# A change to a kernel

A Trainium2 kernel in raw Bass. Each change is traced through the code before it is run; then its result is given, and at the end why.

## The inputs

From the reference program:

~~~python
D_MODEL = 1024
BATCH = 1
SEQ = 512
DEPTH = 2
LRU_WIDTH = D_MODEL
LRU_BLOCKS = 8
LRU_BLOCK = LRU_WIDTH // LRU_BLOCKS
CONV_WIDTH = 4
LRU_C = 8.0
FOX_HEADS = 16
FOX_HEAD_DIM = D_MODEL // FOX_HEADS
FOX_WIDTH = FOX_HEADS * FOX_HEAD_DIM
FOX_BLOCK = 128
MLSTM_HEADS = 8
MLSTM_HEAD_DIM = D_MODEL // MLSTM_HEADS
MLSTM_WIDTH = MLSTM_HEADS * MLSTM_HEAD_DIM
MLSTM_CHUNK = 64
N_BRANCHES = 3
PEER_HEADS = 8
PEER_TOPK = 16
N_KEYS = 128
N_EXPERTS = N_KEYS * N_KEYS
PEER_QDIM = 256
PEER_HALF = PEER_QDIM // 2
PEER_BLOCK = 64
NORM_EPS = 1e-6
IN_SIZES = (LRU_WIDTH, 3 * FOX_WIDTH, FOX_HEADS, 3 * MLSTM_WIDTH, 2 * MLSTM_HEADS, MLSTM_WIDTH, N_BRANCHES * D_MODEL)
IN_COLS = LRU_WIDTH + 3 * FOX_WIDTH + FOX_HEADS + 3 * MLSTM_WIDTH + 2 * MLSTM_HEADS + MLSTM_WIDTH + N_BRANCHES * D_MODEL
kernel_name = 'hybrid_rglru_fox_mlstm_peer'
~~~

The reference program's inputs, by name, type and shape:

~~~text
x: float32 [1, 512, 1024]
norm1_w: float32 [2, 1024]
w_in: float32 [2, 1024, 11296]
lru_conv_w: float32 [2, 4, 1024]
lru_conv_b: float32 [2, 1024]
lru_wa: float32 [2, 8, 128, 128]
lru_ba: float32 [2, 1024]
lru_wx: float32 [2, 8, 128, 128]
lru_bx: float32 [2, 1024]
lru_lambda: float32 [2, 1024]
fox_fgate_b: float32 [2, 16]
mlstm_igate_b: float32 [2, 8]
mlstm_fgate_b: float32 [2, 8]
mlstm_norm_w: float32 [2, 1024]
merge_gate_b: float32 [2, 3072]
w_br_lru: float32 [2, 1024, 1024]
w_br_fox: float32 [2, 1024, 1024]
w_br_mlstm: float32 [2, 1024, 1024]
w_out: float32 [2, 1024, 1024]
norm2_w: float32 [2, 1024]
peer_wq: float32 [2, 1024, 2048]
peer_subkeys1: float32 [2, 128, 128]
peer_subkeys2: float32 [2, 128, 128]
peer_u: float32 [2, 16384, 1024]
peer_v: float32 [2, 16384, 1024]
final_norm_w: float32 [1024]
~~~

## The kernel

This version passes the check below. Parts that the changes do not touch are left out, as marked.

~~~python
from contextlib import ExitStack
from itertools import chain
import concourse.bass as bass
from concourse import mybir
import numpy as np
F32 = mybir.dt.float32
F32R = mybir.dt.float32r
I32 = mybir.dt.int32
U32 = mybir.dt.uint32
ALU = mybir.AluOpType
ACT = mybir.ActivationFunctionType
AX = mybir.AxisListType
ds = bass.ds
P = 128
SEQ = 512
# ... lines 16 to 20 left out
FOX_H, FOX_D = 16, 64
ML_H, ML_D = 8, 128
# ... lines 23 to 34 left out
NROW = ML_H + FOX_H
# ... lines 36 to 40 left out
NCHUNK = N_KEYS
# ... lines 42 to 45 left out
KEPT = 2
SPILLED = NCHUNK // 4 - KEPT
# ... lines 48 to 76 left out
class Count:
    def __init__(self, sem, plan, credit=0):
        self.sem, self.plan, self.credit, self.start = sem, plan, credit, {}
        n = 0
        for phase, (iters, per) in plan.items():
            self.start[phase] = n
            n += iters * per
        self.total = n
    def at(self, L, phase, i, n):
        return L * self.total + i * self.plan[phase][1] + (self.start[phase] + n + self.credit)
# ... lines 87 to 120 left out
def build(nc, x_in, w_stream, w_lru, pvec, nrows, fnorm, u_tab, v_tab, out):
    g_spill = nc.dram_tensor("g_spill", (NCHUNK // 4, P, 4 * ND), F32).ap()
    w_spill = nc.dram_tensor("w_spill", (NB, P, NCHUNK * WB), F32).ap()
    with ExitStack() as ctx:
        def sb(name, shape, dt=F32):
            return ctx.enter_context(nc.sbuf_tensor(name, shape, dt))
        def sem(name):
            return ctx.enter_context(nc.semaphore(name))
        bank = [ctx.enter_context(nc.psum_tensor(f"bank{b}", [P, SEQ], F32)) for b in range(2)]
# ... lines 130 to 133 left out
        vg = sb("vg", [P, 2 * KC, SEQ])
        hn_at = nc.sbuf_base
        hn = sb("hn", [P, TT, D])
        big_at = nc.sbuf_base
        big = sb("big", [P, 2 * KC, SEQ])
        att_at = nc.sbuf_base
        att = sb("att", [P, 8192])
# ... lines 141 to 143 left out
        x = sb("x", [P, TT, D])
# ... lines 145 to 150 left out
        xT = sb("xT", [P, KC, SEQ], F32R)
        junk = nc.alloc_sbuf_tensor_at("junk", [P, KC, SEQ], F32, offset=xT_at)
        w_hi = [sb(f"w_hi{b}", [P, D], F32R) for b in range(2)]
        w_lo = [sb(f"w_lo{b}", [P, D], F32R) for b in range(2)]
        ring = [sb(f"ring{s}", [P, D]) for s in range(4)]
        pv = sb("pv", [P, PV_KEPT])
        nwb = sb("nwb", [P, D])
        yT = big[:, 0:KC, :]
        merged = big[:, KC:2 * KC, :]
        bflat = big[:, :, :].rearrange("p a n -> p (a n)")
# ... lines 161 to 171 stand in the diff
        iota_i = sb("iota_i", [P, TOPK], I32)
        iota_f = sb("iota_f", [P, TOPK])
        stat = sb("stat", [P, 6, TT])
        nwc = sb("nwc", [P, 2, KC])
        hb = sb("hb", [P, 5 * KC])
        nsp = sb("nsp", [P, KC])
        hnw = sb("hnw", [P, KC])
        lp = sb("lp", [P, 3, KC])
        first_expert = sb("first_expert", [P, 1])
        iota_k = sb("iota_k", [P, N_KEYS])
        iota_ki = sb("iota_ki", [P, N_KEYS], I32)
        rows = og[0:NROW, 0:5, :]
        cum = og[0:NROW, 5, :]
        g_row = og[0:ML_H, 6, :]
        G_row = og[0:ML_H, 7, :]
# ... lines 187 to 194 stand in the diff
        f_row = floor[0:NROW, 0, :]
        i_row = floor[0:ML_H, 1, :]
        pickw = floor[:, 0, 0:P]
        lruw = att[:, 6656:6656 + 8 * P].rearrange("p (s g n) -> p s g n", s=4, g=2)
        wgate = att[:, 7680:7680 + KC * GATES]
        gt = [att[:, 6656 + j * SEQ:6656 + (j + 1) * SEQ] for j in range(2)]
        mtmp = att[:, 7680:7680 + SEQ]
# ... lines 202 to 205 left out
        TH = qk
        sc = att[:, 0:1024].rearrange("p (a n) -> p a n", a=2)
        pr = att[:, 1024:2048].rearrange("p (a n) -> p a n", a=2)
        pT = att[:, 2048:3072].rearrange("p (a n) -> p a n", a=2)
        cb = att[:, 3072:4096].rearrange("p (a n) -> p a n", a=2)
        ytok = att[:, 4096:4608].rearrange("p (t n) -> p t n", t=TT)
        nmax, rsum, rinv = (floor[:, 0, 16 * n:16 * n + 16] for n in range(3))
        E = att[:, 0:4096].rearrange("p (a s n) -> p a s n", a=2, s=4)
        gb = att[:, 4096:4608]
        gdm = att[:, 4608:5120].rearrange("p (s n) -> p s n", s=4)
        em = att[:, 5120:6144].rearrange("p (a n) -> p a n", a=2)
        hh = att[:, 6144:7168].rearrange("p (a n) -> p a n", a=2)
        sq = att[:, 7168:8192].rearrange("p (a n) -> p a n", a=2)
# ... lines 219 to 232 left out
        tv = att[:, 2048:2176].rearrange("p (h n) -> p h n", h=PEER_H)
        pick = att[:, 2432:2816].rearrange("p (a k) -> p a k", a=3)
        e1, e2, wts = (pick[:, n, :] for n in range(3))
        wts_s = att[:, 2816:2944]
        actv = att[:, 2944:3072]
        gact = att[:, 3072:3200]
        coef = att[:, 3200:3328]
        ssum = att[:, 3328:3336]
        posu = att[:, 3336:3464].bitcast(U32)
        vflat = vg[:, :, :].rearrange("p a n -> p (a n)")
        wst_at = [vflat[:, 4096:8192], att[:, 4096:8192]]
# ... lines 244 to 246 left out
        hot = [qk[:, 2 * b:2 * b + 2, :].rearrange("p z (t n) -> p z t n", n=N_KEYS) for b in range(2)]
# ... lines 248 to 254 left out
        gin = [qk[:, :, :].rearrange("p a n -> p (a n)")[:, 0:4 * ND].rearrange("p (s n) -> p s n", s=4),
               bflat[:, 0:4 * ND].rearrange("p (s n) -> p s n", s=4)]
        cf = [att[:, n * ND:(n + 1) * ND] for n in range(2)]
# ... lines 258 to 262 left out
        def dcol(buf, at):
            return buf[:, ds(at, 1)]
        subk = pcol("sub", 0, 2 * P).rearrange("p (a n) -> p a n", a=2)
        x_loaded = sem("x_loaded")
        fnw_loaded = sem("fnw_loaded")
        consts_ready = sem("consts_ready")
        pool_step = sem("pool_step")
        params_ready = sem("params_ready")
        wgate_ready = sem("wgate_ready")
        nw_loaded = sem("nw_loaded")
        lruw_ready = sem("lruw_ready")
        w_ready = [sem(f"w_ready{s}") for s in range(4)]
        proj_done = sem("proj_done")
        g_ready = [sem(f"g_ready{q}") for q in range(NG)]
        g_stored = [sem(f"g_stored{s}") for s in range(4)]
# ... lines 278 to 286 left out
        drained_sem = [sem(f"drained{b}") for b in range(8)]
        drained = [Count(drained_sem[s], {p: (n, 1) for p, n in DRAINS.items()}, 1) for s in range(4)]
        work = [dict(N1=(1, 1), G=(1, int(b == 0)), LRU=(2, 2), COLS=(1, int(b == 3)),
                     FQ=(4, (8, 8, 16, 22)[b]), MQ=(4, (4, 4, 6, 6)[b]), N2=(1, 1), WQ=(4, 1),
# ... lines 291 to 314 left out
        y_hi_ready = Count(sem("y_hi_ready"), dict(LRU=(2, 1), FQ=(4, 2), MQ=(4, 1), MC=(4, 1)))
        y_lo_ready = Count(sem("y_lo_ready"), dict(LRU=(1, 2), FQ=(4, 1), MQ=(4, 1), MC=(4, 1)))
# ... lines 317 to 324 left out
        la_ready = Count(sem("la_ready"), dict(LRU=(2, 1)))
        ea_ready = Count(sem("ea_ready"), dict(LRU=(2, 2)))
        q_ready = Count(sem("q_ready"), dict(LRU=(2, 1)))
# ... lines 328 to 334 stand in the diff
        gdm_ready = Count(sem("gdm_ready"), dict(MQ=(4, 2)))
        dec_ready = Count(sem("dec_ready"), dict(MQ=(4, 8)))
        wts_ready = Count(sem("wts_ready"), dict(MQ=(4, 8)))
# ... lines 338 to 358 left out
        dve_step = Count(sem("dve_step"), dict(
            P=(1, 17), GE=(1, 1), LRU=(1, 32), G=(1, 22), FQ=(4, 16), MQ=(4, 6),
            WQ=(3, 82)))
# ... lines 362 to 365 left out
        def stand(eng):
            eng.sem_inc(waits_taken, 1)
# ... lines 368 to 379 left out
        def drnd(L, phase, i):
            return L * NDRAIN + i + DRAIN0[phase]
# ... lines 382 to 389 left out
        def _(sp):
# ... lines 391 to 416 left out
            def store_gelu(L, i, s):
                sp.wait_ge(drained_sem[s], drnd(L, "UE", i) + 2)
                sp.dma_start(g_spill[ds(i, 1), :, s * ND:(s + 1) * ND].rearrange("o p n -> (o p) n"), gst[s])\
                    .then_inc(g_stored[s], 16)
# ... lines 421 to 423 left out
            def load_weights(i, q):
                sp.dma_start(win[q].rearrange("p b i t -> p b (i t)"),
                             w_spill[0:NB - 1, :, ds(4 * WB * i, 4 * WB)].rearrange("b p n -> p b n")).then_inc(w_loaded[q], 16)
            with sp.Fori(0, DEPTH) as L:
# ... lines 428 to 480 left out
                for s in range(2, 4):
                    sp.wait_ge(proj_done, slots_done(L, "VE", 1, s - 3))
                    load_value(L, SPILLED + 1, s)
                for s in range(4):
                    sp.wait_ge(g_stored[s], 16 * SPILLED * (L + 1) + 16)
                stand(sp)
# ... lines 487 to 506 left out
        def _(pool):
            nc.gpsimd.memset(ident[:, :], 0.0).then_inc(pool_step, 1)
            nc.gpsimd.memset(mask_q[:, :], 0.0).then_inc(pool_step, 1)
            nc.gpsimd.memset(mask_k[:, :], 0.0).then_inc(pool_step, 1)
            nc.gpsimd.memset(ones[:, :], 1.0).then_inc(pool_step, 1)
# ... lines 512 to 518 stand in the diff
                                    base=0, pattern=[[-1, P]], channel_multiplier=1).then_inc(consts_ready, 1)
            nc.gpsimd.affine_select(out=mask_k[:, :], in_=mask_k[:, :], compare_op=ALU.is_ge, fill=-NEG,
                                    base=0, pattern=[[1, P]], channel_multiplier=-1).then_inc(consts_ready, 1)
# ... lines 522 to 531 stand in the diff
                stand(pool)
                nc.gpsimd.indirect_dma_start(
                    out=grow[n % NG], out_offset=None, in_=table,
# ... lines 535 to 544 left out
            def split_parts(b, src, n, L, ph, i, k):
                stand(pool)
                nc.gpsimd.tensor_tensor(w_hi[b][:, 0:n], src, ones[:, 0:1].to_broadcast([P, n]), ALU.mult)\
# ... lines 548 to 557 left out
                    pool.wait_ge(proj_done, slots_done(L, ph, i, s - 1))
                    split_parts(s % 2, ring[s][:, :], D, L, ph, i, s)
            def split_rounds(L, ph):
                with pool.Fori(0, ROUNDS[ph]) as i:
                    split_round(L, ph, i)
            with pool.Fori(0, DEPTH) as L:
                pool.wait_ge(wgate_ready, 16 * L + 16)
                pool.wait_ge(proj_done, slots_done(L, "LRU", 0, 0))
                split_parts(1, wgate, KC * GATES, L, "G", 0, 0)
                split_round(L, "LRU", 0, (0,))
                pool.wait_ge(filled[4].sem, filled[4].at(L, "G", 0, 1))
                stand(pool)
# ... lines 570 to 577 stand in the diff
                forget_rows(0)
                split_rounds(L, "FV")
                split_rounds(L, "MA")
                with pool.Fori(0, 3) as i:
                    split_round(L, "FQ", i)
                    pool.wait_ge(filled[7].sem, filled[7].at(L, "FQ", i, LAST_C + 1))
                    stand(pool)
                    forget_rows(i + 1)
                split_rounds(L, "MV")
# ... lines 587 to 594 stand in the diff
                stand(pool)
                gate_rows(0)
                split_round(L, "MQ", 0, (2, 3))
                for i in range(1, 4):
                    pool.wait_ge(filled[6].sem, sums(filled, L, f"G{i - 1}1"))
                    pool.wait_ge(filled[7].sem, sums(filled, L, f"M{i - 1}1"))
                    stand(pool)
# ... lines 602 to 627 left out
        def _(pe):
            for b in range(8):
                pe.sem_inc(drained_sem[b], 1)
            pe.wait_ge(consts_ready, 5)
# ... lines 632 to 679 left out
            def project(L, ph, i, s, x, order=None):
                pe.wait_ge(split_ready.sem, split_ready.at(L, ph, i, s + 1))
                pe.wait_ge(drained_sem[s], drnd(L, ph, i) + 1)
# ... lines 683 to 685 left out
            def project_beside(L, ph, i, x, step, slots=range(4)):
                for s in slots:
                    pe.wait_ge(split_ready.sem, split_ready.at(L, ph, i, s + 1))
                    pe.wait_ge(drained_sem[s], drnd(L, ph, i) + 1)
# ... lines 690 to 698 left out
            def tokens_beside(L, ph, i, hi, lo, step):
                for s in range(4):
                    pe.wait_ge(split_ready.sem, split_ready.at(L, ph, i, s + 1))
                    n = 0
                    for t in range(TT):
                        if s == 0:
                            pe.wait_ge(drained_sem[t], drnd(L, ph, i) + 1)
# ... lines 706 to 716 left out
            def project_tokens(L, ph, i, hi, lo):
                for s in range(4):
# ... lines 719 to 721 left out
                    for t in range(TT):
                        if s == 0:
                            pe.wait_ge(drained_sem[t], drnd(L, ph, i) + 1)
# ... lines 725 to 748 left out
            with pe.Fori(0, DEPTH) as L:
# ... lines 750 to 754 left out
                def gate_products(i, slots=range(4)):
                    pe.wait_ge(lruw_ready, 32 * L + (16 * i + 16))
                    for s in slots:
                        pe.wait_ge(drained_sem[s], drnd(L, "LRU", i) + 2)
# ... lines 759 to 776 left out
                merge(L, "MA", y_hi_lru, ("LRU", 0, 2))
                pe.wait_ge(rows_ready.sem, rows_ready.at(L, "G", 0, 3))
                fill_wait(7, L, "COLS", 0, 0)
                stand(pe)
                for t in range(TT):
                    mm = nc.tensor.transpose(bank[7][:, t * ML_H:(t + 1) * ML_H], g_row[:, t * P:(t + 1) * P],
# ... lines 783 to 789 stand in the diff
                        beside = tokens_beside(L, "MV", 0, of_tile(xT), xl_of_tile, 2)
                    pe.wait_ge(sel_ready.sem, sel_ready.at(L, "FQ", i, 1))
                    n6 = n7 = 0
                    for (kind, u), dense in zip(fox_steps(), fox_beside()):
                        t, h = u % 4, u // 4
                        b = 4 + u % 2
# ... lines 796 to 802 stand in the diff
                        elif kind == "S":
                            pp, hp = h // 2, h % 2
                            if u in (0, 8):
# ... lines 806 to 814 stand in the diff
                            fill_wait(6, L, "FQ", i, n6)
                            for kb in range(t + 1):
                                mm = nc.tensor.transpose(bank[6][:, kb * P:(kb + 1) * P],
                                                         pr[:, u % 2, kb * P:(kb + 1) * P], ident[:, :])
                            mm.then_inc(filled[6].sem, 1)
                            n6 += 1
                        elif kind == "V":
                            pe.wait_ge(drained_sem[6], drained[6].at(L, "FQ", i, u + 1))
                            fill_wait(7, L, "FQ", i, n7)
                            for kb in range(t + 1):
                                mm = nc.tensor.matmul(bank[7][:, 0:FOX_D], pT[:, u % 2, kb * P:(kb + 1) * P],
                                                      v_sb[:, kb, ds(4 * FOX_D * i + FOX_D * h, FOX_D)],
# ... lines 827 to 829 left out
                        else:
                            fill_wait(7, L, "FQ", i, n7)
                            for tt in range(TT):
                                mm = nc.tensor.transpose(bank[7][:, tt * P:(tt + 1) * P], ytok[:, tt, :], ident[:, :])
# ... lines 834 to 839 left out
                merge(L, "MB", y_hi, ("FQ", 3, 1))
# ... lines 841 to 844 left out
                    pe.wait_ge(drained_sem[FILL[name]], sums(drained, L, name) - 1)
                def spread(i, p):
                    def one(name, at):
# ... lines 848 to 854 stand in the diff
                def scores_of(i, p):
                    for s in (2 * p, 2 * p + 1):
                        pe.wait_ge(drained_sem[s], drnd(L, "MQ", i) + 2)
                    for s in range(TT):
                        b = 4 + s % 2
                        fill_wait(b, L, "MQ", i, 2 * p + s // 2)
                        nc.tensor.matmul(bank[b][:, 0:SEQ - s * P], qk[:, 2 * p + 1, s * P:(s + 1) * P],
                                         qk[:, 2 * p, s * P:SEQ], start=True, stop=True)\
# ... lines 863 to 870 left out
                                pe.wait_ge(wts_ready.sem, wts_ready.at(L, "MQ", i, 4 * p + s + 1))
# ... lines 872 to 877 left out
                    pe.wait_ge(ready.sem, ready.at(L, "MQ", i, p + 1))
                    sum_wait(name)
                    nc.tensor.matmul(bank[b][:, :], inv[:, :], src[:, p, :], start=True, stop=True)\
                        .then_inc(filled[b].sem, 1)
# ... lines 882 to 888 stand in the diff
                for i in range(4):
                    if i < 3:
                        beside = project_beside(L, "MQ", i + 1, x_parts(xl_mix), 6)
# ... lines 892 to 902 left out
                    dense()
                    mean(i, 0, f"h{i}0", hh, h_ready)
# ... lines 905 to 911 stand in the diff
                    mean(i, 1, f"h{i}1", hh, h_ready)
                    dense()
# ... lines 914 to 923 left out
                def last_heads():
                    def terms(s, chunks):
                        parts = y_parts(y_hi)
                        for c in chunks:
                            for w, part in ((w_hi, 0), (w_lo, 0), (w_hi, 1)):
                                mm = nc.tensor.matmul(bank[s][:, :], w[s % 2][:, c * P:(c + 1) * P], parts(c)[part],
                                                      start=(c == 0 and w is w_hi and part == 0), stop=(c == KC - 1 and part == 1))
                        return mm
                    pe.wait_ge(y_lo_ready.sem, y_lo_ready.at(L, "MQ", 2, 1))
                    for s in range(2, 4):
                        pe.wait_ge(split_ready.sem, split_ready.at(L, "MC", 0, s + 1))
                        pe.wait_ge(drained_sem[s], drnd(L, "MC", 0) + 1)
                        terms(s, range(KC - 2))
                    pe.wait_ge(y_lo_ready.sem, y_lo_ready.at(L, "MQ", 3, 1))
                    for s in range(2, 4):
                        terms(s, (KC - 2,))
                    pe.wait_ge(y7_lo_ready.sem, y7_lo_ready.at(L, "MQ", 0, 1))
# ... lines 941 to 943 left out
                stand(pe)
# ... lines 945 to 954 left out
                with pe.Fori(0, 4) as i:
                    for s in range(4):
                        project(L, "WQ", i, s, query_parts, (0, 2, 4, 6, 1, 3, 5, 7) if s == 0 else None)
                    for s in range(4):
                        pe.wait_ge(drained_sem[s], drnd(L, "WQ", i) + 2)
# ... lines 960 to 966 left out
                def experts(i, s):
                    pe.wait_ge(hi_done.sem, hi_done.at(L, "UE", i, s + 1))
                    pe.wait_ge(drained_sem[(s + 2) % 4], drnd(L, "UE", i) + 1 + s // 2)
# ... lines 970 to 979 left out
                for s in range(2):
                    pe.wait_ge(drained_sem[s], drnd(L, "UE", 0) + 1)
# ... lines 982 to 1011 left out
                for s in range(4):
                    pe.wait_ge(drained_sem[s], drnd(L, "ACC", 0) + 1)
# ... lines 1014 to 1034 left out
                def last_values(i, s):
# ... lines 1036 to 1038 left out
                    for t in range(DENSE):
                        cols = slice(t * P, t * P + P)
                        terms = ((ch, w_hi), (cl, w_hi), (ch, w_lo))
                        for n, (cc, w) in enumerate(terms):
# ... lines 1043 to 1051 left out
                stand(pe)
# ... lines 1053 to 1056 left out
                    expert_values(last, s, False, False)
                last_values(last, 3)
        @block.scalar
        def _(act):
            act.sem_inc(prob_ready.sem, 2)
            act.wait_ge(x_loaded, 16)
            for stored in g_stored + w_stored:
                act.sem_inc(stored, 16)
            def square_half(t, h):
                nc.scalar.activation(junk[:, 2 * t + h, :], x[:, t, h * SEQ:(h + 1) * SEQ], ACT.Square, scale=D ** -0.5,
                                     accum_out=stat[:, 4 + h, t:t + 1]).then_inc(square_done.sem, 1)
# ... lines 1068 to 1071 left out
            def token_factors(L, ph, there):
# ... lines 1073 to 1076 left out
                for k, t in enumerate(TILES[ph]):
# ... lines 1078 to 1082 left out
            def values_there(L):
                def wait(t):
                    for b in ((4, 5), (6, 7), (0, 1), (2, 3))[t]:
                        act.wait_ge(drained_sem[b], drained[b].at(L, "N1", 0, 0))
                    stand(act)
                return wait
            def evac_norm(L, ph):
                act.wait_ge(nwc_loaded, 80 * L + 80)
                for c, b in enumerate(TURN_BANK[ph]):
                    act.wait_ge(xt_filled.sem, xt_filled.at(L, ph, 0, c + 1))
                    nc.scalar.activation(xT[:, c, :], bank[b][:, :], ACT.Copy, scale=nwc[:, int(ph == "N2"), c:c + 1])\
# ... lines 1094 to 1096 left out
            def values(L, ph, i):
                proj_wait(L, ph, i, 3)
                for t in range(TT):
                    nc.scalar.copy(v_sb[:, t, i * SEQ:(i + 1) * SEQ], bank[t][:, :]).then_inc(drained_sem[t], 1)
            def lru_high(L, i):
                act.wait_ge(lru_done.sem, lru_done.at(L, "LRU", i, 1))
                nc.scalar.copy(y_hi_lru[:, 4 * i:4 * i + 4, :], yT[:, 4 * i:4 * i + 4, :]).then_inc(y_hi_ready.sem, 1)
            def gate(L, ph, branch, i, j):
                proj_wait(L, ph, i, j)
                act.wait_ge(drained_sem[2 + j], drnd(L, ph, i) + 1)
                nc.scalar.activation(gt[j], bank[j][:, :], ACT.Tanh, scale=0.5,
                                     bias=dcol(hb, 2 * i + (2 * KC + branch * KC + j)))\
                    .then_inc(drained_sem[j], 1)
            def merge_gates(L, ph, branch, begun=0):
                with act.Fori(begun, 4) as i:
                    for j in range(2):
                        gate(L, ph, branch, i, j)
                    if ph == "MC":
                        act.wait_ge(merged_ready.sem, merged_ready.at(L, "MC", i, 2))
                        nc.scalar.copy(m_hi[:, ds(2 * i, 2), :], merged[:, ds(2 * i, 2), :]).then_inc(y_hi_ready.sem, 1)
            with act.Fori(0, DEPTH) as L:
                act.wait_ge(layer_done.sem, layer_done.at(L, "L", 0, 0))
# ... lines 1119 to 1132 left out
                def exponential(ph, tile):
                    act.wait_ge(zexp_in.sem, zexp_in.at(L, ph, 0, 1))
                    nc.scalar.activation(tile, tile, ACT.Exp).then_inc(zexp_out.sem, 1)
# ... lines 1136 to 1144 stand in the diff
                    nc.scalar.activation(xc[i][:, s, :], bank[s][:, :], ACT.Identity, scale=pcol("conv_w", (CONV - 1) * KC + k),
                                         bias=pcol("conv_b", k)).then_inc(tap_ready.sem, 1)
                def lru_gates(i, slots):
                    for s in slots:
                        for g in range(2):
                            b = 4 + 2 * (s % 2) + g
                            act.wait_ge(filled[b].sem, filled[b].at(L, "LRU", i, s // 2 + 1))
                            nc.scalar.activation((TI[i] if g else R)[:, s, :], bank[b][:, :], ACT.Tanh, scale=0.5,
# ... lines 1153 to 1162 left out
                def decay_root(i):
                    act.wait_ge(q_ready.sem, q_ready.at(L, "LRU", i, 1))
                    nc.scalar.activation(TH[:, :, :], TH[:, :, :], ACT.Sqrt, scale=-0.25).then_inc(sq_ready.sem, 1)
# ... lines 1166 to 1198 left out
                for i in range(4):
                    n7 = beside = 0
                    todo = []
                    for (kind, u), dense in zip(fox_steps(), fox_beside()):
# ... lines 1203 to 1206 left out
                        if kind == "C":
                            act.wait_ge(filled[7].sem, filled[7].at(L, "FQ", i, n7 + 1))
                            nc.scalar.copy(cb[:, u % 2, :], bank[7][:, :]).then_inc(drained_sem[7], 1)
                            n7 += 1
                        if kind == "T":
                            act.wait_ge(filled[6].sem, filled[6].at(L, "FQ", i, u + 1))
                            nc.scalar.copy(pT[:, u % 2, 0:n], bank[6][:, 0:n]).then_inc(drained_sem[6], 1)
                        if kind == "V":
                            act.wait_ge(filled[7].sem, filled[7].at(L, "FQ", i, n7 + 1))
                            act.wait_ge(rinv_ready.sem, rinv_ready.at(L, "FQ", i, u + 1))
# ... lines 1217 to 1220 left out
                        if kind == "Y":
                            act.wait_ge(filled[7].sem, filled[7].at(L, "FQ", i, n7 + 1))
                            nc.scalar.copy(yT[:, 2 * i + u, :], bank[7][:, :]).then_inc(drained_sem[7], 1)
                            n7 += 1
                            act.wait_ge(drained_sem[7], drained[7].at(L, "FQ", i, n7))
                            nc.scalar.copy(y_hi[:, ds(2 * i + u, 1), :], yT[:, ds(2 * i + u, 1), :])\
                                .then_inc(y_hi_ready.sem, 1)
                        if todo and (kind == "V" or (kind == "T" and u == 0) or (kind == "S" and u < 2)):
                            e = todo.pop(0)
                            ne = (e % 4 + 1) * P
                            act.wait_ge(srow_ready.sem, srow_ready.at(L, "FQ", i, e + 1))
# ... lines 1232 to 1252 left out
                def decay_row(i, p):
                    act.wait_ge(filled[6].sem, sums(filled, L, f"G{i}{p}"))
                    if p:
                        act.wait_ge(dec_ready.sem, dec_ready.at(L, "MQ", i, TT))
                    nc.scalar.copy(gb, bank[6][:, :]).then_inc(drained_sem[6], 1)
                def decays(i, p):
                    act.wait_ge(drained_sem[6], sums(drained, L, f"G{i}{p}"))
                    act.wait_ge(gdm_ready.sem, gdm_ready.at(L, "MQ", i, p + 1))
                    for k in range(TT):
                        gs = gcol[:, k, 2 * i + p:2 * i + p + 1]
                        if k < TT - 1:
                            nc.scalar.activation(E[:, p, k, P:SEQ - k * P], gb[:, (k + 1) * P:], ACT.Exp,
                                                 scale=-1.0, bias=gs)
                        nc.scalar.activation(E[:, p, k, 0:P], gdm[:, k, :], ACT.Exp, scale=-1.0, bias=gs)\
                            .then_inc(dec_ready.sem, 1)
                def floors(i, p):
# ... lines 1269 to 1271 left out
                    nc.scalar.activation(floor[:, p, :], bank[7][:, :], ACT.Exp, scale=-1.0).then_inc(drained_sem[7], 1)
                def numerator(i, p):
                    act.wait_ge(filled[6].sem, sums(filled, L, f"num{i}{p}"))
                    act.wait_ge(ml_y.sem, ml_y.at(L, "MQ", i, p) - 1)
                    nc.scalar.copy(hh[:, p, :], bank[6][:, :]).then_inc(drained_sem[6], 1)
# ... lines 1277 to 1283 left out
                    act.wait_ge(hc_ready.sem, hc_ready.at(L, "MQ", i, p + 1))
# ... lines 1285 to 1288 left out
                def high_part(i):
                    act.wait_ge(ml_y.sem, ml_y.at(L, "MQ", i, 2))
                    nc.scalar.copy(y_hi[:, 2 * i:2 * i + 2, :], yT[:, 2 * i:2 * i + 2, :]).then_inc(y_hi_ready.sem, 1)
# ... lines 1292 to 1323 left out
                act.wait_ge(ml_y.sem, ml_y.at(L, "MQ", 3, 1))
                nc.scalar.copy(y_hi[:, 6, :], yT[:, 6, :]).then_inc(y_hi_ready.sem, 1)
                act.wait_ge(ml_y.sem, ml_y.at(L, "MQ", 3, 2))
                nc.scalar.copy(y_hi[:, 7, :], yT[:, 7, :]).then_inc(y7_hi_ready.sem, 1)
                merge_gates(L, "MC", 2)
                for t in range(TT):
                    act.wait_ge(drained_sem[t], drnd(L, "OUT", 0) + 2)
                    square_half(t, 0)
                def out_there(t):
                    act.wait_ge(drained_sem[t], drnd(L, "OUT", 1) + 2)
# ... lines 1334 to 1338 left out
                with act.Fori(0, 4) as i:
                    for s in range(4):
                        proj_wait(L, "WQ", i, s)
                        nc.scalar.copy(qk[:, s, :], bank[s][:, :]).then_inc(drained_sem[s], 1)
# ... lines 1343 to 1351 left out
                def expert_high(i, s):
                    act.wait_ge(turned.sem, turned.at(L, "UE", i, s + 1))
                    act.wait_ge(proj_done, slots_done(L, "UE", i, s - 1))
                    nc.scalar.copy(w_hi[s % 2][:, :], ring[2 + s % 2][:, :]).then_inc(hi_done.sem, 1)
                def value_high(i, s, later=1):
                    act.wait_ge(w_ready[s], loaded(L, "VE", i))
                    act.wait_ge(proj_done, slots_done(L, "VE", i, s - 1))
                    nc.scalar.copy(w_hi[s % 2][:, :], value_rows[later][s]).then_inc(vhi_done.sem, 1)
                def gelu_of(i, s):
# ... lines 1361 to 1363 left out
                    else:
                        act.wait_ge(g_stored[s], 16 * (L * SPILLED + i) + 16)
# ... lines 1366 to 1374 left out
                def scale_hot(k, s):
                    b, at = s % 2, 16 * (k % 8) + 4 * s
                    act.wait_ge(ones_ready.sem, ones_ready.at(L, "UW", k, s + 1))
                    for j in range(4):
                        ins = nc.scalar.activation(hot1[b][:, j, :], hot1[b][:, j, :], ACT.Copy,
                                                   scale=pickw[:, at + j:at + j + 1])
# ... lines 1381 to 1413 left out
                def coef_high(i, s):
                    act.wait_ge(cf_ready.sem, cf_ready.at(L, "VE", i, s + 1))
                    act.wait_ge(proj_done, slots_done(L, "VE", i, s - 1))
                    nc.scalar.copy(ch[s % 2][:, :], cf[s % 2]).then_inc(ch_ready.sem, 1)
# ... lines 1418 to 1430 left out
        def _(dve):
# ... lines 1432 to 1451 left out
            def diagonal(L, k):
                t = TILES["N1"][k]
                V.tensor_scalar(scaled_id[t], ident[:, :], stat[:, 3, t:t + 1], None, ALU.mult).then_inc(diag_ready.sem, 1)
# ... lines 1455 to 1498 left out
            def merge_round(L, ph, i):
                for j in range(2):
                    dve.wait_ge(proj_done, slots_done(L, ph, i, 3 + j))
                    dve.wait_ge(drained_sem[j], drnd(L, ph, i) + 2)
# ... lines 1503 to 1506 left out
                    V.scalar_tensor_tensor(out=to, in0=gt[j], scalar=1.0, in1=bank[2 + j][:, :],
                                           op0=ALU.add, op1=ALU.mult).then_inc(drained_sem[2 + j], 1)
                    if ph != "MA":
                        dve.wait_ge(drained_sem[2 + j], drnd(L, ph, i) + 2)
                        V.tensor_tensor(dst, dst, mtmp, ALU.add).then_inc(merged_ready.sem, 1)
# ... lines 1512 to 1520 left out
            dve.wait_ge(consts_ready, 5)
            token_factors(0, lambda k: None)
            with dve.Fori(0, DEPTH) as L:
# ... lines 1524 to 1532 left out
                dve.wait_ge(zexp_out.sem, zexp_out.at(L, "P", 0, 1))
# ... lines 1534 to 1560 left out
                def decay(i):
# ... lines 1562 to 1571 left out
                    for s in range(4):
                        dve.wait_ge(drained_sem[s], drnd(L, "LRU", i) + 2)
# ... lines 1574 to 1620 left out
                def gate_sums():
# ... lines 1622 to 1630 left out
                    c.step(V.scalar_tensor_tensor(out=rows[:, 0, :], in0=rows[:, 4, :], scalar=-2.0, in1=f_row,
                                                  op0=ALU.mult, op1=ALU.add))
                    c.wait()
                    yield
                    c.step(V.tensor_tensor_scan(cum, ones[0:NROW, 0:1].to_broadcast([NROW, SEQ]), rows[:, 0, :], 0.0, ALU.mult, ALU.add))
# ... lines 1636 to 1638 left out
                    c.step(V.tensor_tensor(g_row, i_row, cum[0:ML_H, :], ALU.subtract))
# ... lines 1640 to 1642 left out
                    c.wait()
                    yield
                    c.step(V.tensor_tensor(m_row, G_row, cum[0:ML_H, :], ALU.add))
                    c.wait()
                    yield
                    split_rows = ((0, NROW, cum), (G_AT, ML_H, G_row), (M_AT, ML_H, m_row))
                    for at, n, row in split_rows:
                        c.step(V.tensor_copy(row_parts[at:at + n, 0, :], row))
                        yield
                    c.wait()
                    for at, n, row in split_rows:
                        V.tensor_tensor(row_parts[at:at + n, 1, :], row, row_parts[at:at + n, 0, :].bitcast(F32), ALU.subtract)\
# ... lines 1655 to 1659 left out
                for i, pieces in enumerate((10, 10, 5)):
                    if i == 0:
                        next(row_work)
                    merge_round(L, "MA", i)
# ... lines 1664 to 1667 left out
                merge_round(L, "MA", 3)
                with dve.Fori(0, 4) as i:
                    c = Chain(dve, dve_step, L, "FQ", i)
# ... lines 1671 to 1677 left out
                    for u in range(17):
                        if u < 16:
                            t, h = u % 4, u // 4
                            b, n = 4 + u % 2, (u % 4 + 1) * P
                            if t == 0:
                                dve.wait_ge(drained_sem[7], drained[7].at(L, "FQ", i, n7["C", h]))
                            dve.wait_ge(filled[b].sem, filled[b].at(L, "FQ", i, u // 2 + 1))
                            dve.wait_ge(prob_ready.sem, prob_ready.at(L, "FQ", i, u) - 1)
                            V.tensor_tensor(sc[:, u % 2, 0:n], bank[b][:, 0:n], cb[:, h % 2, 0:n], ALU.subtract)\
                                .then_inc(drained_sem[b], 1)
                            dve.wait_ge(drained_sem[b], drained[b].at(L, "FQ", i, u // 2 + 1))
# ... lines 1689 to 1693 left out
                        if u >= 1:
                            dve.wait_ge(prob_ready.sem, prob_ready.at(L, "FQ", i, u))
# ... lines 1696 to 1700 left out
                with dve.Fori(0, 2) as i:
                    for s in range(4):
                        dve.wait_ge(drained_sem[s], drnd(L, "MO", i) + 2)
                        V.tensor_scalar(og[:, 4 * i + s, :], og[:, 4 * i + s, :], 1.0, dcol(hnw, 4 * i + s),
                                        ALU.add, ALU.mult).then_inc(og_done.sem, 1)
# ... lines 1706 to 1716 left out
                        dve.wait_ge(filled[b].sem, filled[b].at(L, "MQ", i, 2 * p + s // 2 + 1))
                        dve.wait_ge(dec_ready.sem, dec_ready.at(L, "MQ", i, 4 * p + s + 1))
                        V.tensor_tensor(E[:, p, s, 0:n], bank[b][:, 0:n], E[:, p, s, 0:n], ALU.mult)\
                            .then_inc(drained_sem[b], 1)
                        dve.wait_ge(drained_sem[b], drained[b].at(L, "MQ", i, 2 * p + s // 2 + 1))
# ... lines 1722 to 1735 left out
                def variance(i, p):
                    dve.wait_ge(filled[7].sem, summed(filled, "q", p, i))
                    dve.wait_ge(dsq_ready.sem, dsq_ready.at(L, "MQ", i, p + 1))
                    V.tensor_tensor(em[:, p, :], bank[7][:, :], em[:, p, :], ALU.add).then_inc(drained_sem[7], 1)
# ... lines 1740 to 1743 left out
                        dve.wait_ge(dev_ready.sem, dev_ready.at(L, "MQ", i, p + 1))
# ... lines 1745 to 1775 left out
                    dve.wait_ge(y_hi_ready.sem, y_hi_ready.at(L, "MQ", 3, 1))
                    V.tensor_tensor(y_lo[:, 6, :], yT[:, 6, :], y_hi[:, 6, :].bitcast(F32), ALU.subtract)\
                        .then_inc(y_lo_ready.sem, 1)
                    dve.wait_ge(y7_hi_ready.sem, y7_hi_ready.at(L, "MQ", 0, 1))
# ... lines 1780 to 1797 left out
                for t in range(TT):
                    dve.wait_ge(drained_sem[t], drnd(L, "OUT", 0) + 2)
# ... lines 1800 to 1855 left out
                def choose(t, w):
# ... lines 1857 to 1872 left out
                    for part in range(2):
# ... lines 1874 to 1908 left out
                        if sparse:
                            c.step(V.tensor_scalar(e2[:, ks], e2[:, ks], first_expert[:, :], None, ALU.add))
                            c.wait()
                            V.scalar_tensor_tensor(out=eidx[:, ks], in0=e1[:, ks], scalar=float(N_KEYS), in1=e2[:, ks],
                                                   op0=ALU.mult, op1=ALU.add).then_inc(eidx_ready.sem, 1)
                        yield
                    w3 = w.rearrange("p (h n) -> p h n", h=PEER_H)
                    V.tensor_tensor(w3, tv, tv[:, :, 0:1].to_broadcast(small), ALU.subtract).then_inc(wsm_in.sem, 1)
# ... lines 1917 to 1946 left out
                for s in range(2, 4):
                    dve.wait_ge(drained_sem[s], drnd(L, "UE", 0) + 1)
# ... lines 1949 to 2008 left out
                def coefs(i, s):
                    q = i % 4
                    if i < KEPT:
                        dve.wait_ge(drained_sem[s], drnd(L, "UE", SPILLED + i) + 2)
                    else:
                        dve.wait_ge(g_loaded[i % 2], 16 * (L * (SPILLED // 2) + i // 2))
# ... lines 2015 to 2052 left out
                def residual(k):
# ... lines 2054 to 2058 left out
                    for h in range(2):
                        b = (4, 5, 6, 7, 0, 1)[2 * t + h]
                        xs = x[:, t, SEQ * h:SEQ * h + SEQ]
                        V.tensor_tensor(xs, bank[b][:, :], xs, ALU.add).then_inc(drained_sem[b], 1)
# ... lines 2063 to 2115 left out
    for L in range(DEPTH):
# ... lines 2117 to 2145 left out
~~~

## The check

Each version is built for the chip and then run in the instruction-level simulator with its race detector on. The run must end, and the outputs must be finite and agree with the reference within bounds. A version can fail by a data race, a semaphore race, a deadlock, NaN or inf, wrong values, a read of memory that it has not written, or a refusal by the build. The simulator fills memory that was never written with NaN and refuses most reads of bytes that still belong to an earlier tile.

## Change 1, to the kernel above

~~~diff
--- before.py
+++ after.py
@@ -161,11 +161,15 @@
         v_sb = vg[:, 0:KC, :].rearrange("p (t a) c -> p t (a c)", t=TT)
         og = vg[:, KC:2 * KC, :]
         qk = sb("qk", [P, 4, SEQ])
-        fox_qk = [att[:, 4608:4608 + 4 * SEQ].rearrange("p (a n) -> p a n", a=4), qk]
+        fox_more = sb("fox_more", [P, 2, SEQ])
+        fox_proj = [att[:, 4608:4608 + 4 * SEQ].rearrange("p (a n) -> p a n", a=4), qk]
+        fox_second = [fox_more, att[:, 6656:6656 + 2 * SEQ].rearrange("p (a n) -> p a n", a=2)]
+        fox_q = [[[fox_proj[z][:, 2 * pp, :], fox_second[z][:, pp, :]] for pp in range(2)] for z in range(2)]
+        fox_k = [[fox_proj[z][:, 2 * pp + 1, :] for pp in range(2)] for z in range(2)]
         ident = sb("ident", [P, P])
         scaled_id = [hn[:, t, D - P:D] for t in range(TT)]
         ones = sb("ones", [P, P])
-        head_hot = sb("head_hot", [64 + ML_H, ML_H])
+        q_scale = sb("q_scale", [P, 2])
         inv = sb("inv", [P, P])
         mask_q = sb("mask_q", [P, P])
         mask_k = sb("mask_k", [P, P])
@@ -187,8 +191,8 @@
         m_row = og[0:ML_H, 2, :]
         G_AT, M_AT = 32, 64
         row_parts_at = nc.sbuf_base
-        row_parts = sb("row_parts", [M_AT + ML_H, 2, SEQ], F32R)
-        sel = sb("sel", [M_AT + ML_H, 4, P], F32R)
+        row_parts = sb("row_parts", [P, 2, SEQ], F32R)
+        sel = sb("sel", [P, 4, P], F32R)
         gst_all = nc.alloc_sbuf_tensor_at("gst", [P, 4 * ND], F32, offset=row_parts_at)
         gcol = sb("gcol", [P, TT, ML_H])
         floor = sb("floor", [P, 2, SEQ])
@@ -328,7 +332,7 @@
         sq_ready = Count(sem("sq_ready"), dict(LRU=(2, 1)))
         lru_done = Count(sem("lru_done"), dict(LRU=(2, 1)), 1)
         merged_ready = Count(sem("merged_ready"), dict(MB=(4, 2), MC=(4, 2)), 1)
-        sel_ready = Count(sem("sel_ready"), dict(FQ=(4, 1), MQ=(4, 1)))
+        sel_ready = Count(sem("sel_ready"), dict(FQ=(4, 1), MQ=(4, 2)))
         srow_ready = Count(sem("srow_ready"), dict(FQ=(4, 16)))
         prob_ready = Count(sem("prob_ready"), dict(FQ=(4, 16)), 2)
         rinv_ready = Count(sem("rinv_ready"), dict(FQ=(4, 16)))
@@ -512,7 +516,9 @@
             nc.gpsimd.memset(inv[:, :], 1.0 / P).then_inc(pool_step, 1)
             nc.gpsimd.iota(iota_i[:, :], pattern=[[1, TOPK]], base=0, channel_multiplier=0).then_inc(pool_step, 1)
             nc.gpsimd.iota(iota_ki[:, :], pattern=[[1, N_KEYS]], base=0, channel_multiplier=0).then_inc(pool_step, 1)
-            pool.wait_ge(pool_step, 7)
+            nc.gpsimd.memset(q_scale[:, :], FOX_D ** -0.5).then_inc(pool_step, 1)
+            nc.gpsimd.memset(row_parts[:, :, :], 0.0).then_inc(pool_step, 1)
+            pool.wait_ge(pool_step, 9)
             nc.gpsimd.affine_select(out=ident[:, :], in_=ident[:, :], compare_op=ALU.not_equal, fill=1.0,
                                     base=0, pattern=[[-1, P]], channel_multiplier=1).then_inc(consts_ready, 1)
             nc.gpsimd.affine_select(out=mask_q[:, :], in_=mask_q[:, :], compare_op=ALU.is_ge, fill=NEG,
@@ -522,10 +528,11 @@
             nc.gpsimd.tensor_copy(iota_f[:, :], iota_i[:, :]).then_inc(consts_ready, 1)
             nc.gpsimd.tensor_copy(iota_k[:, :], iota_ki[:, :]).then_inc(consts_ready, 1)
             pool.wait_ge(consts_ready, 5)
-            nc.gpsimd.tensor_tensor(head_hot[:, :], ident[0:M_AT + ML_H, G_AT:G_AT + ML_H],
-                                    ident[0:M_AT + ML_H, M_AT:M_AT + ML_H], ALU.add).then_inc(pool_step, 1)
-            pool.wait_ge(pool_step, 8)
-            pool.wait_ge(consts_ready, 5)
+            nc.gpsimd.affine_select(out=q_scale[:, 0:1], in_=q_scale[:, 0:1], compare_op=ALU.is_ge, fill=0.0,
+                                    base=FOX_D - 1, pattern=[[0, 1]], channel_multiplier=-1).then_inc(pool_step, 1)
+            nc.gpsimd.affine_select(out=q_scale[:, 1:2], in_=q_scale[:, 1:2], compare_op=ALU.is_ge, fill=0.0,
+                                    base=-FOX_D, pattern=[[0, 1]], channel_multiplier=1).then_inc(pool_step, 1)
+            pool.wait_ge(pool_step, 11)
             def gather(L, table, n):
                 if n >= NG:
                     pool.wait_ge(g_used.sem, g_used.at(L, "U", 0, n - NG + 1))
@@ -570,8 +577,8 @@
                 split_round(L, "LRU", 0, (1, 2, 3))
                 split_round(L, "LRU", 1)
                 def forget_rows(i):
-                    nc.gpsimd.tensor_copy(sel[0:NROW, :, :], ident[0:NROW, ds(4 * i + ML_H, 4)]
-                                          .unsqueeze(2).to_broadcast([NROW, 4, P])).then_inc(sel_ready.sem, 1)
+                    nc.gpsimd.tensor_copy(sel[:, :, :], ident[:, ds(4 * i + ML_H, 4)]
+                                          .unsqueeze(2).to_broadcast([P, 4, P])).then_inc(sel_ready.sem, 1)
                 split_round(L, "FZ", 0)
                 pool.wait_ge(xt_filled.sem, xt_filled.at(L, "N1", 0, 1))
                 stand(pool)
@@ -587,8 +594,9 @@
                 split_rounds(L, "MB")
                 split_rounds(L, "MO")
                 def gate_rows(i):
-                    nc.gpsimd.tensor_copy(sel[:, 0:2, :], head_hot[:, ds(2 * i, 2)]
-                                          .unsqueeze(2).to_broadcast([M_AT + ML_H, 2, P])).then_inc(sel_ready.sem, 1)
+                    for n, at in enumerate((G_AT, M_AT)):
+                        nc.gpsimd.tensor_copy(sel[:, 2 * n:2 * n + 2, :], ident[:, at + 2 * i:at + 2 * i + 2]
+                                              .unsqueeze(2).to_broadcast([P, 2, P])).then_inc(sel_ready.sem, 1)
                 split_round(L, "MQ", 0, (0, 1))
                 pool.wait_ge(filled[7].sem, filled[7].at(L, "MQ", 0, 0))
                 pool.wait_ge(filled[6].sem, filled[6].at(L, "MQ", 0, 0))
@@ -783,7 +791,6 @@
                                              ident[0:ML_H, 0:ML_H])
                 mm.then_inc(filled[7].sem, 1)
                 for i in range(4):
-                    fq = fox_qk[i % 2]
                     if i < 3:
                         beside = project_beside(L, "FQ", i, x_parts(xl_mix), 2)
                     else:
@@ -796,7 +803,7 @@
                         if kind == "C":
                             fill_wait(7, L, "FQ", i, n7)
                             for part in range(2):
-                                mm = nc.tensor.matmul(bank[7][:, :], sel[0:NROW, u, :], row_parts[0:NROW, part, :],
+                                mm = nc.tensor.matmul(bank[7][:, :], sel[:, u, :], row_parts[:, part, :],
                                                       start=(part == 0), stop=(part == 1))
                             mm.then_inc(filled[7].sem, 1)
                             n7 += 1
@@ -806,9 +813,8 @@
                                 for s in (2 * pp, 2 * pp + 1):
                                     pe.wait_ge(drained_sem[s], drnd(L, *fox_round(i)) + 2)
                             fill_wait(b, L, "FQ", i, u // 2)
-                            rowsel = slice(FOX_D * hp, FOX_D * hp + FOX_D)
-                            nc.tensor.matmul(bank[b][:, 0:(t + 1) * P], fq[rowsel, 2 * pp, t * P:(t + 1) * P],
-                                             fq[rowsel, 2 * pp + 1, 0:(t + 1) * P], start=True, stop=True)\
+                            nc.tensor.matmul(bank[b][:, 0:(t + 1) * P], fox_q[i % 2][pp][hp][:, t * P:(t + 1) * P],
+                                             fox_k[i % 2][pp][:, 0:(t + 1) * P], start=True, stop=True)\
                                 .then_inc(filled[b].sem, 1)
                         elif kind == "T":
                             pe.wait_ge(prob_ready.sem, prob_ready.at(L, "FQ", i, u + 1))
@@ -848,7 +854,7 @@
                         b = FILL[name]
                         sum_wait(name)
                         for part in range(2):
-                            mm = nc.tensor.matmul(bank[b][:, :], sel[at:at + ML_H, p, :], row_parts[at:at + ML_H, part, :],
+                            mm = nc.tensor.matmul(bank[b][:, :], sel[:, 2 * (at == M_AT) + p, :], row_parts[:, part, :],
                                                   start=(part == 0), stop=(part == 1))
                         mm.then_inc(filled[b].sem, 1)
                     return (lambda: one(f"G{i}{p}", G_AT)), (lambda: one(f"M{i}{p}", M_AT))
@@ -882,7 +888,7 @@
                 for s in range(4):
                     project(L, "MQ", 0, s, x_parts(xl_mix))
                     if s == 1:
-                        pe.wait_ge(sel_ready.sem, sel_ready.at(L, "MQ", 0, 1))
+                        pe.wait_ge(sel_ready.sem, sel_ready.at(L, "MQ", 0, 2))
                     if s in (1, 2):
                         for one in spread(0, s - 1):
                             one()
@@ -905,7 +911,7 @@
                     num_den(i, 1)
                     dense()
                     if i < 3:
-                        pe.wait_ge(sel_ready.sem, sel_ready.at(L, "MQ", i + 1, 1))
+                        pe.wait_ge(sel_ready.sem, sel_ready.at(L, "MQ", i + 1, 2))
                         spread(i + 1, 0)[0]()
                     dense()
                     mean(i, 0, f"q{i}0", sq, hsq_ready)
@@ -1136,9 +1142,14 @@
                 exponential("P", lp[:, 0, :])
                 def fox_query_key(i, s):
                     proj_wait(L, *fox_round(i), s)
-                    nc.scalar.activation(fox_qk[i % 2][:, s, :], bank[s][:, :], ACT.Copy,
-                                         scale=FOX_D ** -0.5 if s % 2 == 0 else 1.0)\
-                        .then_inc(drained_sem[s], 1)
+                    if s % 2:
+                        nc.scalar.copy(fox_k[i % 2][s // 2], bank[s][:, :]).then_inc(drained_sem[s], 1)
+                    else:
+                        if i == 1:
+                            act.wait_ge(drained_sem[2 + s // 2], drnd(L, "MA", 3) + 2)
+                        nc.scalar.activation(fox_q[i % 2][s // 2][0], bank[s][:, :], ACT.Copy, scale=q_scale[:, 0:1])
+                        nc.scalar.activation(fox_q[i % 2][s // 2][1], bank[s][:, :], ACT.Copy, scale=q_scale[:, 1:2])\
+                            .then_inc(drained_sem[s], 1)
                 def last_tap(i, s):
                     k = 4 * i + s
                     proj_wait(L, "LRU", i, s)
~~~

### Trace

1. Hunks in order.
 - Tiles: adds `fox_more` [P,2,512]; `fox_proj` is the old `fox_qk`; `fox_second`, `fox_q` and `fox_k` are views, one in att columns 6656:7680. `head_hot` goes and `q_scale` [P,2] comes.
 - `row_parts` and `sel` go from 72 to 128 partitions.
 - `sel_ready` in MQ becomes 2 per round.
 - Pool constants: two more memsets (wait 9), two affine_selects (wait 11).
 - `forget_rows` writes all of `sel`.
 - `gate_rows` writes sel slots 0:2 and 2:4, two increments.
 - PE: C, S and spread products contract over 128 partitions; two waits ask for 2.
 - ACT: `fox_query_key` writes two masked queries per even slot, with a new wait at i == 1.

2. Space. 4 KiB is added per partition; partition counts cost nothing, since a tile reserves its bytes on all 128. Printed tiles in bytes:
 - vg, big and att: 3 x 32768 = 98304.
 - hn, x, xT, the four w tiles and ring: 5 x 16384 = 81920, giving 180224.
 - nwb 4096 and qk 8192: 192512.
 - row_parts 4096, sel 2048, floor 4096: 202752.
 - ident, ones, inv and two masks 2560, iota_k and iota_ki 1024: 206336.
 - fox_more 4096: 210432.
 - iota_i, iota_f, stat, nwc, hb, nsp, hnw, lp, first_expert, gcol and q_scale: 64+64+96+64+160+32+32+96+4+128+8 = 748, giving 211180.

 The Trainium skill's SBUF page gives about 208 KiB usable. That leaves about 1,600 for `pv` and any tile in left-out lines. `sub` alone takes 256 floats of the parameter columns (1024 bytes if kept), conv_w and conv_b 40 more. `PV_KEPT` is left out, so the total cannot be closed. Nothing printed exceeds the limit, but the margin is narrow.

3. Pool counts. Before the wait: memsets of ident, mask_q, mask_k, ones and inv (5), two iotas (7), `q_scale` (8), `row_parts` (9). `pool_step` 9 matches. Two affine_selects bring 11, matching the last wait. The second `consts_ready` wait was a repeat; the first stands above. All operands are SBUF. Whether memset takes an F32R output is not stated; the printed Pool copies already write F32R `sel`, which shows the dtype is accepted for output there, not for memset. It stays a small risk.

4. q_scale values. Column 0 keeps 0.125 where 63 - p >= 0, so partitions 0 to 63. Column 1 keeps it where p - 64 >= 0, so 64 to 127. The fills are 0.0. The selects run after the memset has completed (wait 9) and touch separate columns.

5. Is q_scale complete when ACT reads it? ACT never waits on `pool_step`. Pool reaches its first `split_parts` only after `pool.wait_ge(pool_step, 11)`; the PE projects after `split_ready`; ACT reads after `proj_wait`. That chain orders both selects before the first activation.

6. row_parts zeroing against DVE. The memset completes before wait 9 passes, and the five `consts_ready` increments come after it. DVE and PE both wait `consts_ready, 5`. So `V.tensor_copy(row_parts[at:at + n, 0, :], row)` cannot meet the memset.

7. Values of the C product. Forget head slot u of round i selects partition 8 + 4i + u: 8 to 11 at i=0, 20 to 23 at i=3. All other partitions of `sel` are zero. In layer 0 row_parts partitions 24:32, 40:64 and 72:128 are zero by memset, the rest are written by the three split rows. Are the G and M rows in place before C now reads them? PE passed `rows_ready.at(L, "G", 0, 3)`, and the split loop has three entries; its increment line is left out, but 3 agrees with the three entries.

8. Layer 1. `gst_all` lies over row_parts, at 4*ND floats. The memset is not repeated, so does partition 100 hold NaN? `store_gelu` stores `gst[s]` from there, so finite gelu outputs remain. `sel` is rewritten on all partitions, so these terms are 0 times a finite value: exact zero. The bytes have been written, by both the memset and gst. They were written as F32 and are now read as F32R; the Trainium skill does not state a refusal for that, and a zero weight removes any rounding effect.

9. Does the wider sel write race gst stores? The old write covered partitions 0:24 of the same columns, while each store DMA spans all partitions. SP's waits on `g_stored` at `16 * SPILLED * (L + 1) + 16` cover all of a DMA's partitions at once, followed by `stand(sp)`. Ordering that covers partition 0 covers partition 127.

10. gate_rows. Round i writes slots 0,1 from ident columns 32+2i and 33+2i, slots 2,3 from 64+2i and 65+2i. `spread` picks `2 * (at == M_AT) + p`: 0 or 1 for G, 2 or 3 for M. At i=3, p=1 that is column 39 or 71, head 7. Correct. Overwrites for i wait for the sums G{i-1}1 and M{i-1}1, the last readers of all four slots. Round 0 waits for banks 6 and 7 up to MQ; C products all filled bank 7 before.

11. sel_ready. Per layer 4 + 8 = 12. FQ i needs 12L+i+1; MQ i needs 12L+4+2i+2: 6 at i=0, 12 at i=3, 24 at the last round of layer 1. Pool makes 4 forget increments and 2 per gate round. These agree. Only Pool increments it, in order, and both printed MQ waits ask 2.

12. Scores. `fox_q[z][pp][hp]` is [128, 512] with the other head's 64 partitions zero; `fox_k[z][pp]` holds both heads. The K=128 product is head hp's score, scaled once by 0.125. Slot mapping: s even writes pp = s//2 query, s odd writes key at 2pp+1. Output stays at most 512 columns, one bank.

13. The two activations. Only the second increments `drained_sem[s]`. Can the PE read the first output early? ScalarE is strict FIFO by the skill's tensor engine page, and the second reads the same bank with the same length behind the first, so its completion follows the first's. The count per slot remains one. A [P,1] scale on a Copy activation also appears in `evac_norm`, and the scalar page allows pointer scales.

14. Aliasing of att 6656:7680 with `gt`. Round 1 is projected during FQ i=0, right after MA. DVE's merge reads gt[j] and increments `drained_sem[2 + j]`. ACT waits `drained_sem[2 + s // 2]` at `drnd(L, "MA", 3) + 2`: s=0 guards gt[0], columns 6656:7168; s=2 guards gt[1], 7168:7680. This is the post-drain value, as `merge_round` and lru waits use. Could another increment meet it? The next on semaphore 2 is ACT's own at s=2, on 3 ACT's own at s=3, both later in program order. No cycle: DVE's MA 3 precedes its FQ loop and needs from ACT only gates that ACT already issued.

15. Other reuse. Round 3 overwrites during FQ i=2; its projection follows all round 1 scores on the PE, whose matmuls complete in program order, and ACT waits the projection. `fox_more` is reused at round 2 likewise, after round 0 scores. After FQ, MB gates write gt, but `proj_wait` for MB comes from PE work behind `merge(L, "MB", ...)`, after the last S of i=3. lruw shares the columns but its printed readers come before MA. MV's evacuation call is left out, lines 202 to 205 likewise; no other printed view is written in 6656:7680 during FQ.

16. Weighing. No printed line yields a race, deadlock or wrong value. The riskiest new access is round 1's write over gt[0] and gt[1], closed by the i == 1 wait. What remains is a build refusal: first the narrow space margin, then the F32R memset or F32R reading of gst bytes. The forecast is that it passes.

Verdict before the run: it passes the check (chance of passing: 75 in 100).

### Result

The version was refused by the build.

~~~text
AssertionError: memset: ap has dtype dt.float32r, which MEMSET cannot write (the compiler back end fails NEFF generation with NCC_IXCG864, an ISA check); memset a float32 bitcast of the access pattern instead, ap.bitcast(dt.float32), which fills it with the constant's float32 bits (a float32r matmul truncates the low 12 mantissa bits of whatever the tile holds)
  line 2154, in kernel: build(nc, *args, out)
  line 510, in build: @block.gpsimd
  line 520, in _: nc.gpsimd.memset(row_parts[:, :, :], 0.0).then_inc(pool_step, 1)
~~~

## Trying a fix

The message refuses a memset whose access pattern has dtype float32r, at line 520 of the built kernel: `nc.gpsimd.memset(row_parts[:, :, :], 0.0)`. `row_parts` is declared F32R, and the change added this memset so that the partitions newly read by the K=128 products hold zeros. Step 3 left the dtype open as a small risk. The Pool copies into F32R `sel` are another instruction and prove nothing for a memset. A repair can write the same zeros through a pattern that MEMSET can write: a float32 bitcast of the same bytes, as DVE already uses on `row_parts` when it subtracts the high part. Dropping the memset would leave unwritten bytes under a zero weight, NaN in layer 0. The other new memset writes `q_scale`, which is F32, and the other printed memsets raised no refusal.

~~~diff
--- before.py
+++ after.py
@@ -518,5 +518,5 @@
             nc.gpsimd.iota(iota_ki[:, :], pattern=[[1, N_KEYS]], base=0, channel_multiplier=0).then_inc(pool_step, 1)
             nc.gpsimd.memset(q_scale[:, :], FOX_D ** -0.5).then_inc(pool_step, 1)
-            nc.gpsimd.memset(row_parts[:, :, :], 0.0).then_inc(pool_step, 1)
+            nc.gpsimd.memset(row_parts[:, :, :].bitcast(F32), 0.0).then_inc(pool_step, 1)
             pool.wait_ge(pool_step, 9)
             nc.gpsimd.affine_select(out=ident[:, :], in_=ident[:, :], compare_op=ALU.not_equal, fill=1.0,
~~~

The bitcast names the same 4 KiB per partition as float32, and zero has the same bits in both dtypes, so the products still meet finite zeros. The increment stays, so `pool_step` still reaches 9 and 11, and no space is added. The tiles were allocated before this line was reached. Left open are the affine_selects with step 0 on `q_scale`, the gst bytes read as F32R in layer 1, and the reuse of att columns 6656:7680. A pass is likely. Chance of passing: 80 in 100.

The patched version read memory that it had not written, or went out of bounds.

~~~text
RuntimeError: Attempt to read data for sbuf tensor row_parts (id: 50) accessed memory that's potentially conflicting with
  - gst_58 (line 196, 
~~~

### A second try, on top of the first

The bitcast worked: the build refusal is gone and a fault it hid shows. The message, cut after `gst_58 (line 196,`, refuses a read of `row_parts` on bytes that belong to `gst_all`. That tile lies at `row_parts_at`, over all 128 partitions. Pool zeroes `row_parts` once, before `with pool.Fori(0, DEPTH) as L:`; layer 0's UE phase then writes gst over it. In layer 1, DVE rewrites only partitions 0:24, 32:40 and 64:72, but the first C product reads all 128, so 24:32, 40:64 and 72:128 still belong to gst. Step 8's argument from finite values ignores that ownership. The zeroing must recur in each layer, after the last gst use and before DVE's split rows. The place before `forget_rows(0)`, where Pool already rewrites `sel` over gst bytes, supplies both. Moving gst would cost 6 KiB.

~~~diff
--- before.py
+++ after.py
@@ -518,6 +518,5 @@
             nc.gpsimd.iota(iota_ki[:, :], pattern=[[1, N_KEYS]], base=0, channel_multiplier=0).then_inc(pool_step, 1)
             nc.gpsimd.memset(q_scale[:, :], FOX_D ** -0.5).then_inc(pool_step, 1)
-            nc.gpsimd.memset(row_parts[:, :, :].bitcast(F32), 0.0).then_inc(pool_step, 1)
-            pool.wait_ge(pool_step, 9)
+            pool.wait_ge(pool_step, 8)
             nc.gpsimd.affine_select(out=ident[:, :], in_=ident[:, :], compare_op=ALU.not_equal, fill=1.0,
                                     base=0, pattern=[[-1, P]], channel_multiplier=1).then_inc(consts_ready, 1)
@@ -533,5 +532,5 @@
             nc.gpsimd.affine_select(out=q_scale[:, 1:2], in_=q_scale[:, 1:2], compare_op=ALU.is_ge, fill=0.0,
                                     base=-FOX_D, pattern=[[0, 1]], channel_multiplier=1).then_inc(pool_step, 1)
-            pool.wait_ge(pool_step, 11)
+            pool.wait_ge(pool_step, 10)
             def gather(L, table, n):
                 if n >= NG:
@@ -583,4 +582,6 @@
                 pool.wait_ge(xt_filled.sem, xt_filled.at(L, "N1", 0, 1))
                 stand(pool)
+                nc.gpsimd.memset(row_parts[:, :, :].bitcast(F32), 0.0).then_inc(pool_step, 1)
+                pool.wait_ge(pool_step, L + 11)
                 forget_rows(0)
                 split_rounds(L, "FV")
~~~

Pool waits for each memset at 11 and 12 before it splits the MA weights. DVE's first `merge_round` waits for products of those weights, and the row copies likely come after it, so the zeros land first. The constants now count 8 and 10. The gst stores should be ordered before the memset as they are before the `sel` write: SP waits for all four before one `stand(sp)`. The main risk is a row copy or gst access in left-out lines that this order misses. Chance of passing: 82 in 100.

The patched version passed the check.

The run confirms the bitcast and the memset in each layer. The memset's place after the last gst use and before the row copies rests partly on left-out lines; the pass with the race detector on bears it out, and the printed code alone does not show it. The second message names the tile that owns the bytes and shows no wrong value. The patched version was not run on a chip. The patch cures both faults for the check and keeps the whole change, at the price of one Pool memset and one wait on it in each layer. "Moving gst would cost 6 KiB" and "where Pool already rewrites `sel` over gst bytes" guess at `ND`, which is left out. The waits `8` and `10` were tested only with the move.

## Why change 1 failed

The first rule is the one the build states: MEMSET cannot write a float32r output. It acts while the Pool block is traced, so no count, ordering or value decides it. Before the change, every printed Pool memset wrote a tile of the default F32 dtype, and on Pool float32r tiles were written by `tensor_copy` and `tensor_tensor`.

The second rule is the check's own: most reads are refused on bytes that still belong to another tile placed over the same memory. It goes by who wrote the bytes last, not by whether their values are finite or meet a zero weight. Before the change, the printed products read `row_parts[0:NROW, ...]` and `row_parts[at:at + ML_H, ...]`, which are just the partitions that DVE writes again in each layer. A product over all 128 partitions therefore needs every partition written again in each layer after the last use of `gst_all`; one memset before the layer loop serves layer 0 alone.

On a chip. The build refuses this version, so no program exists and nothing reaches a chip.

The trace in hindsight. Step 3 reached the right line and asked the right question: "Whether memset takes an F32R output is not stated". It then left it as "a small risk" on the strength of the copies into `sel`, though a dtype accepted for one instruction shows nothing for another. Comparing the declared dtypes would have shown that this printed memset alone had a float32r tile, which deserved the first rank. Step 16 instead put space first and forecast a pass. The space sum recounts to 211180 bytes, and the patched version, which allocates the same tiles, was built and passed.

Step 8 saw that the memset is not repeated and that `gst_all` lies over `row_parts`, then found the leftover values harmless because they are finite under a zero weight, and readable because "The bytes have been written". The first try's run refused such a read. The question to ask was which tile wrote them last, not what they hold.

Step 13 is loose: it takes strict FIFO queue order as completion order, which the cited page does not say of ScalarE. The patched version keeps those two activations as they were and passed with the race detector on, so the conclusion held for the check, though the run does not prove the argument.

To carry over. When a change adds a memset, compare the tile's declared dtype with what MEMSET can write: a float32r output is refused, while a float32 bitcast of the same access pattern is accepted. A copy that writes the same dtype is no evidence for the memset. When a change widens a read of a tile that shares its bytes with another, check in each loop pass which tile wrote the added bytes last; a fill before the loop covers only the first pass.
